# A change to a kernel

A Trainium2 kernel in Tile. Each change is traced through the code before it is run; then its result is given, and at the end why.

## The inputs

From the reference program:

~~~python
D_MODEL = 1024
BATCH = 1
SEQ = 512
DEPTH = 1
D_RNN = 1280
RNN_BLOCKS = 10
RNN_BW = D_RNN // RNN_BLOCKS
CONV_W = 4
LRU_C = 8.0
N_HEADS = 8
HEAD_DIM = 128
D_ATT = N_HEADS * HEAD_DIM
KV_RANK = 256
IDX_HEADS = 8
IDX_DIM = 64
TOPK_MAX = 256
Q_BLOCK = 128
IDX_SCALE = IDX_DIM ** -0.5 * IDX_HEADS ** -0.5
ATT_SCALE = HEAD_DIM ** -0.5
N_GROUPS = 4
EXP_PER_GROUP = 8
N_EXPERTS = N_GROUPS * EXP_PER_GROUP
TOP_K_INNER = 2
D_EXPERT = 512
MOE_BLOCK = 128
N_BRANCH = 2
EPS = 1e-6
SPLITS = (D_RNN, D_RNN, D_ATT, KV_RANK, IDX_HEADS * IDX_DIM, IDX_DIM, IDX_HEADS, N_BRANCH * D_MODEL)
D_IN = sum(SPLITS)
DEPTH_2 = 2
GRID_W = 64
NA_HEADS = 8
NA_HEAD_DIM = 64
NA_WIDTH = NA_HEADS * NA_HEAD_DIM
NA_WIN_ROWS = 8
NA_WIN_COLS = 16
NA_COL_BLOCK = NA_WIN_COLS
NA_KEY_COL_BLOCK = 2 * NA_WIN_COLS
DIFF_HEADS = 4
DIFF_HEAD_DIM = 64
DIFF_QK_WIDTH = DIFF_HEADS * 2 * DIFF_HEAD_DIM
DIFF_V_WIDTH = DIFF_HEADS * 2 * DIFF_HEAD_DIM
MLA_HEADS = 8
MLA_NOPE_DIM = 64
MLA_V_DIM = 64
def setup_inputs(seed=0):
    out = dict(first_inputs(seed))
    for name, value in second_inputs(seed + 1).items():
        if name != "x":
            out[name + "_2"] = value
    return out
def setup_inputs(seed=0):
    import zlib
    import numpy as np
    out = dict(_drawn_inputs(seed))
    spreads = {}
    factors = {'b_mod': 3.206,
     'norm1_g': 5.235,
     'conv_b': 6.79,
     'b_rg_a': 8.0,
     'b_rg_x': 8.0,
     'kv_norm_g': 8.0,
     'norm2_g': 7.306,
     'b_group': 7.373,
     'b_expert': 8.0,
     'final_g': 5.48,
     'b_gate_2': 8.0,
     'na_rpb_2': 8.0,
     'diff_lambda_2': 6.224,
     'diff_subln_g_2': 8.0,
     'mla_q_norm_g_2': 8.0,
     'mla_kv_norm_g_2': 8.0,
     'w_mla_qb_2': 5.013,
     'w_mla_kvb_2': 2.988}
    for name, (base, spread) in spreads.items():
        noise = np.random.default_rng([zlib.crc32(name.encode()), seed]).standard_normal(out[name].shape)
        drawn = base * np.exp(spread * noise) if base else spread * noise
        out[name] = __import__('jax').numpy.asarray(drawn.astype(out[name].dtype))
    for name, factor in factors.items():
        out[name] = (out[name] * factor).astype(out[name].dtype)
    return out
~~~

## The kernel

This version passes the check below. Parts that the changes do not touch are left out, as marked.

~~~python
import math
from contextlib import ExitStack
import numpy as np
import concourse.bass as bass
import concourse.tile as tile
from concourse import mybir
from concourse.bass import ds
F32 = mybir.dt.float32
F32R = mybir.dt.float32r
BF16 = mybir.dt.bfloat16
I32 = mybir.dt.int32
AF = mybir.ActivationFunctionType
OP = mybir.AluOpType
AX = mybir.AxisListType.X
PSUM = bass.MemoryType.PSUM
DRAM = bass.MemoryType.DRAM
# ... lines 17 to 22 left out
def constants():
# ... lines 24 to 37 left out
    for name, rot in (("rope8", 16), ("rope16", 32)):
# ... lines 39 to 41 left out
        cs = np.stack([np.cos(ang), np.sin(ang)], 0).astype(np.float32)
        c[name] = np.ascontiguousarray(cs.transpose(2, 0, 1, 3))
    m = np.zeros((128, 4, 32), np.float32)
    for n in range(4):
        ks = min(max(16 * n - 8, 0), 32)
        for q in range(128):
            qc = 16 * n + q // 8
            ws = min(max(qc - 8, 0), 48)
# ... lines 50 to 53 left out
def build(ctx, tc, I, out, dbg=None):
    nc = tc.nc
    V, S, G, PE = nc.vector, nc.scalar, nc.gpsimd, nc.tensor
    cp = ctx.enter_context(tc.tile_pool(name="cp", bufs=1))
    sb = ctx.enter_context(tc.tile_pool(name="sb", bufs=1))
    pp = ctx.enter_context(tc.tile_pool(name="pp", bufs=1, space=PSUM))
    dr = ctx.enter_context(tc.tile_pool(name="dr", bufs=1, space=DRAM))
    load = nc.sync.dma_start
    NB = dict(PG=24, PT=6, SG=5, SA=7, LO=4, RAW=3, WH=3, WL=3, SM=24)
    uid = [0]
    def t_(shape, dt, tag, name):
        uid[0] += 1
        return sb.tile(shape, dt, tag=tag, bufs=NB[tag], name=f"{name}_{uid[0]}")
    def pg(name, dt=F32R, shape=(128, 2, 512)):
        return t_(list(shape), dt, "PG", name)
    def pt_(name, dt=F32R, shape=(128, 2, 512)):
        return t_(list(shape), dt, "PT", name)
    def weave(*streams):
        live = [[g, n, 0] for g, n in streams]
# ... lines 73 to 96 left out
    def sa(name, w=512, dt=F32):
        return t_([128, w], dt, "SA", name)
    def sm(name, w, dt=F32):
        return t_([128, w], dt, "SM", name)
# ... lines 101 to 103 left out
    def trp(name):
        return mmp(name, "tr")
    def const(name, shape, dt=F32):
        return cp.tile(list(shape), dt, name=name)
    def f(ap):
        return ap.bitcast(F32)
    def split(hi, lo, src, eng=None):
        S.copy(hi, src)
        (eng or V).tensor_tensor(lo, src, f(hi), OP.subtract)
# ... lines 113 to 130 left out
    def columns(specs, tag):
        rows = t_([128, 128], F32, "SG", f"rows{tag}")
# ... lines 133 to 138 left out
        ps = trp(f"rowst{tag}")
# ... lines 140 to 243 left out
        lo = t_([128, 2, 512], F32R, "LO", name)
# ... lines 245 to 254 left out
    class FM:
        def __init__(self, W, xs, base, end, eng=None):
# ... lines 257 to 273 left out
        def early(self, cols, name="fm"):
            o = []
            for fm, c0 in cols:
                o0 = fm.fetch(c0)
                hi = t_([128, 8, 128], F32R, "WH", "wh")
# ... lines 279 to 285 left out
        def tile(self, c0, w=128, name="fm"):
            o = self.fetch(c0)
            ps = mmp(name)
            kt = len(self.xs)
            for (k0, g), raw in zip(self.kgs, self.raws):
                hi = t_([128, g, w], F32R, "WH", "wh")
                lo = t_([128, g, w], F32R, "WL", "wl")
                split(hi, lo, raw[:, :, o:o + w], self.eng)
                xs = self.xs[k0:k0 + g]
                mmk(ps[0:w, :], [((hi[:, k], lo[:, k]), (x[:, 0], x[:, 1])) for k, x in enumerate(xs)],
                    k0 == 0, k0 + g == kt)
            return ps
    class TM:
        def __init__(self, kt, W, c0, n, name="tm", lead=0, tail=0):
# ... lines 300 to 314 left out
        def piece(self, p, page=None):
            k0, k1, g1 = p
            raw = self.fetch(k0)
            if page is not None:
                hi, lo = page("wh"), page("wl")
            else:
                hi = t_([128, g1, self.n], F32R, "WH", "wh")
# ... lines 322 to 324 left out
        def prepare(self):
            if self.first is None:
                self.first = [self.piece(p) for p in self.pieces[:self.lead]]
            return self
        def run(self, xs, evac, nxt=None):
            n, kt = self.n, self.kt
            pss = [None] * 4
            def products(i, k, g, hi, lo):
                if pss[i] is None:
                    pss[i] = mmp(f"{self.name}{i}")
                tk = slice(i * 128, (i + 1) * 128)
# ... lines 336 to 357 left out
    def dense_tm_g(xs, W, c0, n, evac, name="tm", **k):
        yield from TM(len(xs), W, c0, n, name, **k).run(xs, evac)
    def lagging(gen, later, lag=1):
        for _ in gen:
# ... lines 362 to 366 left out
        for _ in dense_tm_g(*a, **k):
# ... lines 368 to 380 left out
    for i in range(4):
        sq = t_([128, 1024], F32, "WH", "sq")
        ms = sm("ms", 1)
        S.activation(sq, xt[i], AF.Square, accum_out=ms)
        V.tensor_scalar(ms, ms, 1.0 / 1024, 1e-6, OP.mult, OP.add)
        S.activation(xt[i], xt[i], AF.Copy, scale=rsqrt(ms, 1))
# ... lines 387 to 392 left out
    def mod_weights(j):
        raws = []
        k0 = 0
        while k0 < 8:
            big = PLAN[j][k0 // 2]
            g = 4 if big else 2
            raw = t_([128, g, 2, 256], F32, "RAW" if big else "PT", "raw")
# ... lines 400 to 405 left out
    def index_weights(j):
        raw = pg("qiw", F32)
# ... lines 408 to 420 left out
        ps = trp("modc")
# ... lines 422 to 437 left out
    def index_queries(j, raw):
        hi = t_([128, 2, 512], F32R, "WH", "wh")
        lo = t_([128, 2, 512], F32R, "WL", "wl")
        split(hi, lo, raw, G)
        for m in range(4):
            cs = slice(m * 128, m * 128 + 128)
# ... lines 444 to 464 left out
        S.activation(c, ps, AF.Copy, scale=r)
# ... lines 466 to 469 left out
    ps = fm.tile(4352, 72)
# ... lines 471 to 476 left out
    ps = trp("wit")
# ... lines 478 to 548 left out
    def rg_first(b, keep):
# ... lines 550 to 553 left out
        wh, wl = w2[:, 0], w2[:, 1]
        split(wh, wl, wr)
        ps = fmx.tile(128 * b)
        y = sa("xc")
        S.activation(y, ps, AF.Identity, bias=col["conv_b"][:, b:b + 1], scale=col["conv_w"][:, 30 + b:31 + b])
# ... lines 559 to 564 left out
    def rg_gates(b, w2, xc, y, keep):
        wh, wl = w2[:, 0], w2[:, 1]
# ... lines 567 to 572 left out
        S.activation(t, pr, AF.Sigmoid, bias=col["b_rg_a"][:, b:b + 1])
        S.activation(gx, pi, AF.Sigmoid, bias=col["b_rg_x"][:, b:b + 1])
        G.tensor_tensor(gx, gx, y, OP.mult)
        keep.append((b, t, gx))
    def rg_decay(keep):
# ... lines 578 to 589 left out
        ys = []
# ... lines 591 to 602 left out
        ps = fmg.tile(1280 + 128 * b)
        g2 = sg("g2")
        S.activation(g2, ps, AF.Square, scale=math.sqrt(0.044715))
        V.scalar_tensor_tensor(g2, g2, 1.0, ps, OP.add, OP.mult)
        S.activation(g2, g2, AF.Tanh, scale=math.sqrt(2.0 / math.pi))
# ... lines 608 to 612 left out
    def rg_lru():
        prev = []
        for g in range(6):
# ... lines 616 to 627 left out
            if g < 5:
                prev = rg_decay(keep)
# ... lines 630 to 645 left out
    def mod_rows(m0, m1):
        for m in range(m0, m1):
            a = pt_("macc", F32, (128, 1024))
            c0 = 2048 + m * 1024
            for k in range(8):
                raw = pg("raw", F32, (128, 1024))
# ... lines 652 to 658 left out
            for hf in range(2):
                cs = slice(hf * 512, hf * 512 + 512)
# ... lines 661 to 698 left out
    for l in range(2):
# ... lines 700 to 704 left out
        ls = const(f"ls{l}", [128, 2])
        V.tensor_reduce(ls, lp.rearrange("p (a b) -> p a b", a=2), AX, OP.add)
        exp_small(ls, ls, 2)
        nlam = const(f"nlam{l}", [128, 1])
# ... lines 709 to 711 left out
        sgc = const(f"sgc{l}", [128, 1])
# ... lines 713 to 716 left out
    def queries(h):
        ps = fmq.tile(2560 + 128 * h)
        p = pg("qT")
        split(p[:, 0], p[:, 1], ps)
        qT[h] = p
    def gate_b():
        for d in range(10, 16):
            gate(d)
            yield
    att = []
    kv = {}
    def latent_kv(g):
        raw = t_([128, 2, 2, 256], F32, "RAW", "raw")
        for n, nm in enumerate(("w_uk", "w_uv")):
            load(raw[:, n], I[nm][0].rearrange("(k p) h d -> p k (h d)", p=128)[:, :, g * 256:g * 256 + 256])
        hi = t_([128, 2, 2, 256], F32R, "WH", "wh")
        lo = t_([128, 2, 2, 256], F32R, "WL", "wl")
        split(hi, lo, raw)
        kps, vps = [], []
        for hh in range(2):
            ps = mmp("ak")
            ks = slice(hh * 128, (hh + 1) * 128)
            mmk(ps, [((hi[:, 0, k, ks], lo[:, 0, k, ks]), (cT[k][:, 0], cT[k][:, 1])) for k in range(2)], True, True)
            p = pg("kP")
            split(p[:, 0], p[:, 1], ps)
            kps.append(p)
        for u in range(2):
            ps = mmp("av")
            for m in range(2):
                tk = slice((2 * u + m) * 128, (2 * u + m + 1) * 128)
                mmk(ps[:, m * 256:(m + 1) * 256], [((cT[k][:, 0, tk], cT[k][:, 1, tk]), (hi[:, 1, k], lo[:, 1, k]))
                                                   for k in range(2)], True, True)
            p = pg("vP")
            split(p[:, 0], p[:, 1], ps)
# ... lines 751 to 753 left out
    def att_score(h, i):
# ... lines 755 to 763 left out
        ps = trp("as")
        tk = slice(i * 128, (i + 1) * 128)
        mm3(ps[:, 0:n], (q[:, 0, tk], q[:, 1, tk]), (kP[:, 0, 0:n], kP[:, 1, 0:n]), True, True)
        if i % 2 == 0:
            Pr["bm"] = t_([128, 2, 512], F32, "LO", "bm")
# ... lines 769 to 771 left out
        mx = sm("mx", 1)
        V.tensor_reduce(mx, bm, AX, OP.max)
        V.tensor_scalar(mx, mx, -1.0, -SHIFT, OP.mult, OP.add)
        su = sm("su", 1)
        S.activation(bm, bm, AF.Sigmoid, bias=mx, accum_out=su)
# ... lines 777 to 779 left out
    def att_out(h, j):
        n = 512 - 128 * j
        b = trp("apt")
        for i in range(j, 4):
            PE.transpose(b[:, (i - j) * 128:(i - j + 1) * 128], Pr[h, i][:, j * 128:(j + 1) * 128], ident)
        pt = pt_("pt")
        split(pt[:, 0, 0:n], pt[:, 1, 0:n], b[:, 0:n])
        return lambda: att_products(h, j, pt)
    def att_products(h, j, pt):
# ... lines 789 to 792 left out
        hd = slice((h % 2) * 128, (h % 2) * 128 + 128)
        mm3(po[:, j * 128:512], (vP[j][:, 0, hd], vP[j][:, 1, hd]), (pt[:, 0, 0:n], pt[:, 1, 0:n]), j == 0, j == 3)
        if j == 3:
            p = pg("att")
            split(p[:, 0], p[:, 1], po)
# ... lines 798 to 801 left out
    for d in range(8):
        ps = fmb.tile(128 * d)
# ... lines 804 to 808 left out
        G.tensor_tensor(v, v, a, OP.add)
        p = pg("mT")
        hi, lo = (p[:, n].rearrange("p (c r) -> p r c", r=8) for n in range(2))
        split(hi, lo, v.rearrange("p (r c) -> p r c", r=8))
        mT.append(p)
    def row(name, src):
        t = pg(name, F32, (128, 1024))
        load(t, src.partition_broadcast(128))
        return t
    g1R = row("g1R", mod_d[0])
    carved = [None, 1024]
    def carve(name, shape, dt=F32):
        n = int(np.prod(shape[1:]))
        if carved[1] + n > 1024:
            carved[0], carved[1] = carve_pages.pop(0), 0
        a = carved[0][:, carved[1]:carved[1] + n]
        carved[1] += n
        if len(shape) == 3:
            a = a.rearrange("p (a b) -> p a b", b=shape[2])
        elif len(shape) == 4:
            a = a.rearrange("p (a b c) -> p a b c", b=shape[2], c=shape[3])
        return a if dt == F32 else a.bitcast(dt)
# ... lines 831 to 840 stand in the diff
        h1.append(x)
    iota = carve("iota", [128, 128])
    load(iota, I["k_iota"])
    aid = const("aid", [128, 4, 2])
    load(aid, I["k_aid"])
    trif = sg("trif", 128)
    load(trif, I["k_tri"])
    tri = const("tri", [128, 128], BF16)
    V.tensor_copy(tri, trif)
    oneb = const("oneb", [128, 128], BF16)
    V.memset(oneb, 1.0)
    sh2R = row("sh2R", mod_d[1])
    sc2R = row("sc2R", mod_d[2])
    u2_d = dr.tile([512, 1024], F32, name="u2_d")
    wge = t_([128, 8, 36], F32, "SG", "wge")
    load(wge[:, :, 0:4], I["w_group"][0].rearrange("(k p) n -> p k n", p=128))
    load(wge[:, :, 4:36], I["w_expert"][0].rearrange("(k p) n -> p k n", p=128))
    wgh = t_([128, 8, 36], F32R, "SG", "wgh")
    wgl = t_([128, 8, 36], F32R, "SG", "wgl")
    split_sb(wgh, wgl, wge)
    bge = const("bge", [36, 1])
# ... lines 862 to 866 left out
    def ev_mix(hf):
        cs = slice(hf * 512, hf * 512 + 512)
        def ev(i, ps):
            t = sg("mixt")
            V.tensor_tensor(t, ps, g1R[:, cs], OP.mult)
            V.tensor_tensor(h1[i][hf], h1[i][hf], t, OP.add)
            sts[i] = bn_part(h1[i][hf], sts.get(i), hf, 2)
            if hf == 0:
                hss[i] = pt_("u2", F32, (128, 1024))
            G.tensor_tensor(hss[i][:, cs], h1[i][hf], sc2R[:, cs], OP.mult)
            if hf:
                modulated(i)
        return ev
    def modulated(i):
        r = rms_of(bn_done(sts[i]), 1e-6)
        u = hss[i]
        for hf in range(2):
            cs = slice(hf * 512, hf * 512 + 512)
            V.scalar_tensor_tensor(u[:, cs], u[:, cs], r, sh2R[:, cs], OP.mult, OP.add)
        later.append(lambda: logits(i, u))
    def logits(i, u):
# ... lines 888 to 890 left out
        for q in range(2):
            b = trp("u2t")
            for k in range(4):
                PE.transpose(b[:, k * 128:(k + 1) * 128], u[:, (4 * q + k) * 128:(4 * q + k + 1) * 128], ident)
            p = pt_("u2T")
            split(p[:, 0], p[:, 1], b)
            for k in range(4):
                cs = slice(k * 128, k * 128 + 128)
                ks.append(((wgh[:, 4 * q + k], wgl[:, 4 * q + k]), (p[:, 0, cs], p[:, 1, cs])))
        mmk(lg[0:36, i * 128:(i + 1) * 128], ks, True, True)
    for hf in range(2):
        lagging(dense_tm_g(mT, I["w_out"][0], hf * 512, 512, ev_mix(hf), "mix", tail=3 * hf), later, 2)
    rio = carve("rio", [128, 32])
    V.tensor_scalar(rio, iota[:, 0:32], -1.0, 32.0, OP.mult, OP.add)
    lgs = sg("lgs")
    S.activation(lgs[0:36, :], lg[0:36, :], AF.Identity, bias=bge)
    ps = trp("lgt")
    for i in range(4):
        PE.transpose(ps[:, i * 36:(i + 1) * 36], lgs[0:36, i * 128:(i + 1) * 128], ident[0:36, 0:36])
    lt = carve("lt", [128, 4, 36])
    V.tensor_copy(lt, ps[:, 0:144].rearrange("p (i n) -> p i n", n=36))
    def bc(ap, n):
        return ap.unsqueeze(2).to_broadcast([128, 4, n])
    def br(ap, n):
        return ap.unsqueeze(1).to_broadcast([128, 4, n])
    def first_max(vals, n, name, oh):
        mx = carve(name + "m", [128, 4])
        V.tensor_reduce(mx, vals, AX, OP.max)
        V.tensor_tensor(oh, vals, bc(mx, n), OP.is_equal)
# ... lines 920 to 922 left out
        V.tensor_tensor(oh, oh, bc(ix, n), OP.is_equal)
# ... lines 924 to 930 left out
    V.tensor_tensor(es.rearrange("p i (g e) -> p i g e", g=4), lt[:, :, 4:36].rearrange("p i (g e) -> p i g e", g=4),
                    pen.unsqueeze(3).to_broadcast([128, 4, 4, 8]), OP.add)
# ... lines 933 to 936 left out
    ob = const("ob", [128, 4, 32], BF16)
    V.tensor_tensor(ob, oh[:, :, 0], oh[:, :, 1], OP.add)
    ps = trp("rank")
    for i in range(4):
        for k in range(i + 1):
            PE.matmul(ps[:, i * 32:(i + 1) * 32], tri if k == i else oneb, ob[:, k], start=k == 0, stop=k == i)
    for k in range(4):
        PE.matmul(ps[:, 128:160], oneb, ob[:, k], start=k == 0, stop=k == 3)
    cnt = const("cnt", [128, 1])
    V.tensor_reduce(cnt, ps[:, 128:160], AX, OP.max)
    cnti = const("cnti", [128, 1], I32)
    V.tensor_copy(cnti, cnt)
    rank = const("rank", [128, 4, 2])
    rt = sg("rt", 256).rearrange("p (i j n) -> p i j n", i=4, j=2)
    V.tensor_tensor(rt, oh, ps[:, 0:128].rearrange("p (i n) -> p i n", n=32).unsqueeze(2).to_broadcast([128, 4, 2, 32]), OP.mult)
    V.tensor_reduce(rank, rt, AX, OP.add)
    pay = const("pay", [128, 4, 2, 32], F32R)
    payg = const("payg", [128, 4, 2, 64], F32R)
    for j in range(2):
        V.tensor_tensor(pay[:, :, j], oh[:, :, j], bc(aid[:, :, j], 32), OP.mult)
    CAP = 64
    slot_tiles = [(const(f"tok{n}", [128, w], I32), const(f"ids{n}", [128, w], I32), const(f"gts{n}", [128, w]))
                  for n, w in enumerate((16, 32))]
    def halves(dst, src, paired):
# ... lines 961 to 963 left out
        return [(dst[0:CAP], s2[0:CAP, 0]), (dst[CAP:128], s2[CAP:128, 1])]
    def slots(tiles, base, paired):
        tok, ids, gt = tiles
# ... lines 967 to 970 left out
        R = pt_("R", F32R, (128, 8, 128))
        n = CAP if paired else 128
        for o in range(0, 128, n):
            V.tensor_tensor(R[:, :, o:o + n], iota[:, 0:n].unsqueeze(1).to_broadcast([128, 8, n]),
                            rb.rearrange("p i j -> p (i j)").unsqueeze(2).to_broadcast([128, 8, n]), OP.is_equal)
        ps = trp("slots")
        for m in range(8):
            PE.matmul(ps[:, 0:32], R[:, m], pay[:, m // 2, m % 2], start=m == 0, stop=m == 7)
        a = ps[:, 0:32]
        z = sg("sz", 32)
        V.tensor_scalar(z, a, 0.0, 1000000.0, OP.is_equal, OP.mult)
        V.scalar_tensor_tensor(z, z, -1.0, a, OP.add, OP.add)
        for d, s in halves(ids, z, paired):
            V.tensor_copy(d, s)
        V.tensor_scalar(tok, ids, 1, None, OP.logical_shift_right)
        def gates():
            ps = trp("slotg")
            for m in range(8):
                PE.matmul(ps[:, 0:64], R[:, m], payg[:, m // 2, m % 2], start=m == 0, stop=m == 7)
# ... lines 990 to 994 left out
        return tok, ids, gt, gates
    tok0, ids0, gt0, gates0 = slots(slot_tiles[0], 0, True)
    ge = carve("ge", [128, 4, 4])
    V.tensor_tensor(ge, gl, bc(gm, 4), OP.subtract)
    S.activation(ge, ge, AF.Sigmoid, bias=shiftc)
# ... lines 1000 to 1010 left out
    for j in range(2):
        S.activation(gate[:, :, j], ex, AF.Sigmoid, scale=1.0 - 2 * j)
        V.tensor_tensor(gate[:, :, j], gate[:, :, j], gw, OP.mult)
    gth = const("gth", [128, 4, 2], F32R)
    gtl = const("gtl", [128, 4, 2], F32R)
# ... lines 1016 to 1020 left out
    def normalizer(gcol, bcol, gvec, bvec, dst):
        gR = row("lng", gvec)
        bR = row("lnb", bvec)
        pages = []
        def norm(i, v, mv, var, later=None):
            r, nm = ln_stat(mv, var)
            if gcol is None:
                eng = V if i == 3 else G
                for cs in (slice(0, 512), slice(512, 1024)):
                    S.activation(v[:, cs], v[:, cs], AF.Identity, bias=nm, scale=r)
                    eng.tensor_tensor(v[:, cs], v[:, cs], gR[:, cs], OP.mult)
                    eng.tensor_tensor(v[:, cs], v[:, cs], bR[:, cs], OP.add)
                    load(dst(i)[:, :, cs], v[:, cs])
                return
            S.activation(v, v, AF.Identity, bias=nm, scale=r)
            if later is None:
# ... lines 1037 to 1039 left out
        def turn(i, v):
            if not pages:
                pages.extend(pg("xT") for _ in range(8))
            tk = slice(i * 128, (i + 1) * 128)
            for q in range(2):
                b = trp("xt")
                s = sg("xs")
                for k in range(4):
                    PE.transpose(b[:, k * 128:(k + 1) * 128], v[:, (4 * q + k) * 128:(4 * q + k + 1) * 128], ident)
                for k in range(4):
                    kk, c = 4 * q + k, slice(k * 128, k * 128 + 128)
                    S.activation(s[:, c], b[:, c], AF.Identity, bias=bcol[:, kk:kk + 1], scale=gcol[:, kk:kk + 1])
                    split(pages[kk][:, 0, tk], pages[kk][:, 1, tk], s[:, c])
            G.tensor_tensor(v, v, gR, OP.mult)
            G.tensor_tensor(v, v, bR, OP.add)
            load(dst(i), v)
        return norm, pages
    def with_eps(mv, eps):
        v = sm("bvr", 1)
        V.tensor_scalar(v, mv[:, 1:2], eps, None, OP.add)
# ... lines 1060 to 1066 stand in the diff
        G.memset(x, 0.0)
# ... lines 1068 to 1082 stand in the diff
        xl = pt_("xl", F32R, (128, 8, 128))
        for q in range(2):
            b = trp("xgt")
            for k in range(4):
                PE.transpose(b[:, k * 128:(k + 1) * 128], xg[:, (4 * q + k) * 128:(4 * q + k + 1) * 128], ident)
            split(xh[:, 4 * q:4 * q + 4], xl[:, 4 * q:4 * q + 4], b.rearrange("p (k n) -> p k n", n=128))
        return xh, xl
    def expert_in(W1, W3, xh, xl):
        pss = []
        for W in (W1, W3):
            ps = mmp("e1")
# ... lines 1094 to 1107 stand in the diff
        hp = pt_("hp")
        split(hp[:, 0], hp[:, 1], b)
        py = [mmp("e2") for _ in range(2)]
# ... lines 1111 to 1128 stand in the diff
        xT = pt_("xx", F32, (128, 8, 128))
        cols = xg.rearrange("p (a j) -> p j a", j=8)
        for q in range(2):
            b = trp("xgt")
            for k in range(4):
                PE.transpose(b[:, k * 128:(k + 1) * 128], cols[:, 4 * q + k], ident)
            (V.tensor_copy if q else S.copy)(xT[:, 4 * q:4 * q + 4].rearrange("p k n -> p (k n)"), b)
        return xT
    def both(ps, lhs, rhs, start, stop):
# ... lines 1138 to 1144 stand in the diff
            ps = mmp("e1")
            for q in range(4):
                ws = []
                for h in range(2):
                    raw = t_([128, 2, 512], F32, ("PG", "PG", "WH", "WL")[q], "w13")
                    load(raw, W[h][:, 2 * q:2 * q + 2])
# ... lines 1151 to 1159 stand in the diff
            PE.transpose(b[:, k * 128:(k + 1) * 128], cols[:, k], ident)
# ... lines 1161 to 1203 stand in the diff
        with tc.If(most > base):
            tok, ids, gt, gates = slots(slot_tiles[1], base, False)
            gates()
# ... lines 1207 to 1224 stand in the diff
        V.tensor_scalar(mx, mx, -scale, -SHIFT, OP.mult, OP.add)
        su = sm("su", 1)
        S.activation(dst, ps, AF.Sigmoid, bias=mx, scale=scale, accum_out=su)
        V.reciprocal(su, su)
        return su
    def p_transposed(Ps, j, name):
        b = trp(name)
        for i in range(4):
            PE.transpose(b[:, i * 128:(i + 1) * 128], Ps[i][:, j * 128:(j + 1) * 128], ident)
        p = pt_("pt")
        split(p[:, 0], p[:, 1], b)
        return p
    def rope_rows(t, sl, half, tab, nh, i0, ni):
        x1 = t[:, :, :, sl:sl + half]
        x2 = t[:, :, :, sl + half:sl + 2 * half]
        cs = tab[:, 0, i0:i0 + ni].unsqueeze(2).to_broadcast([128, ni, nh, half])
        sn = tab[:, 1, i0:i0 + ni].unsqueeze(2).to_broadcast([128, ni, nh, half])
# ... lines 1242 to 1245 left out
        V.tensor_tensor(x1, x1, cs, OP.mult)
        V.tensor_tensor(x1, x1, tmp[0], OP.subtract)
        V.tensor_tensor(x2, x2, cs, OP.mult)
        V.tensor_tensor(x2, x2, tmp[1], OP.add)
    def layer(l, xT, nav_tm, x_in, x_mid, x_out):
        w_in2 = I["w_in_2"][l]
        m_d = dr.tile([8, 128, 512], F32, name=f"m_d{l}")
        t_d = dr.tile([24, 128, 512], F32, name=f"t_d{l}")
        fq = FM(w_in2, xT, 0, 512)
        fk = FM(w_in2, xT, 512, 1024)
# ... lines 1256 to 1262 left out
        def ev_nav(i, ps):
            p = pg("nav")
            split(p[:, 0], p[:, 1], ps)
            nav[i * 128] = p
        for _ in nav_tm.run(xT, ev_nav):
            pass
        for o in (64, 192, 320):
            p = pg("nav")
# ... lines 1271 to 1275 left out
        def na_score(u, _):
            h, n2 = u // 2, u % 2
            if n2 == 0:
                if h % 2 == 0:
                    na_qk(h // 2)
                nP["bt"] = sa("nab")
# ... lines 1282 to 1284 left out
            ps = trp("nas")
            ps3 = ps.rearrange("p (n r c) -> p n r c", n=2, r=8)
            s = sa("nasm")
            s3 = s.rearrange("p (n r c) -> p n r c", n=2, r=8)
            for m in range(2):
                n = 2 * n2 + m
                ks = min(max(16 * n - 8, 0), 32)
                tk = slice(n * 128, n * 128 + 128)
                mm_stacked(ps3[:, m], q, kv[:, :, ks:ks + 32], h % 2, tk)
                off = (16, 8, 8, 0)[n]
                bv = bt.rearrange("p (r c) -> p r c", c=64)[:, :, off:off + 32]
                G.tensor_tensor(s3[:, m], bv, colmask[:, n].unsqueeze(1).to_broadcast([128, 8, 32]), OP.add)
            V.scalar_tensor_tensor(s, ps, 0.125, s, OP.mult, OP.add)
            mx = sm("mx2", 2)
            V.tensor_reduce(mx, s.rearrange("p (n k) -> p n k", n=2), AX, OP.max)
            V.tensor_scalar(mx, mx, -1.0, -SHIFT, OP.mult, OP.add)
            su = sm("su2", 2)
            for m in range(2):
                S.activation(s[:, m * 256:(m + 1) * 256], s[:, m * 256:(m + 1) * 256], AF.Sigmoid,
                             bias=mx[:, m:m + 1], accum_out=su[:, m:m + 1])
            V.reciprocal(su, su)
            P = sa("naP")
# ... lines 1307 to 1310 left out
        def na_av(u, _):
            b = trp("napt")
            for c in range(4):
                PE.transpose(b[:, c * 128:(c + 1) * 128], nP[u][:, c * 128:(c + 1) * 128], ident)
            pt = pt_("napt")
            split(pt[:, 0], pt[:, 1], b)
            return lambda: na_products(u, pt)
        def na_products(u, pt):
            h, n2 = u // 2, u % 2
            hc = slice(h * 64, h * 64 + 64)
# ... lines 1321 to 1330 left out
            if n2:
                if h % 2 == 0:
                    nP["of"] = sa("naof")
                of = nP["of"]
                S.copy(of[64 * (h % 2):64 * (h % 2) + 64], po[0:64])
                if h % 2:
                    p = pg("na_out")
                    split_sb(p[:, 0], p[:, 1], of)
                    na_out.append(p)
        fgs = [FM(w_in2, xT, 3744 + 1024 * b, 3744 + 1024 * (b + 1)) for b in range(3)]
# ... lines 1341 to 1346 left out
        def gates(b, dst, ds_=range(8)):
            for d in ds_:
                load(t_d[dst + d], gate(b, d))
                yield
        def branch(b, xs, src, mT=None):
            fb = FM(I["w_branch_2"][l, b], xs, 0, 1024)
# ... lines 1353 to 1393 left out
        def df_score(h, i):
            q, kk = qk[0][h], qk[1][h]
            tk = slice(i * 128, (i + 1) * 128)
# ... lines 1397 to 1412 left out
        def df_products(h, j, pt):
# ... lines 1414 to 1418 left out
            if j == 3:
                sq = sa("dfsq")
# ... lines 1421 to 1473 left out
        def mla_kv():
# ... lines 1475 to 1477 left out
            for tt in (1, 0):
                raw = t_([128, 2, 8, 64], F32, "RAW", "raw")
                for k in range(2):
                    load(raw[:, k], wkv[:, k, tt])
                hi = t_([128, 2, 512], F32R, "WH", "wh")
                lo = t_([128, 2, 512], F32R, "WL", "wl")
                split(hi, lo, raw.rearrange("p k h d -> p k (h d)"))
                for i in range(4):
                    ps = mmp("mkv")
                    tk = slice(i * 128, (i + 1) * 128)
                    for k in range(2):
                        if tt:
                            mm3(ps, (ckT[k][:, 0, tk], ckT[k][:, 1, tk]), (hi[:, k], lo[:, k]), k == 0, k == 1)
                        else:
                            mm3(ps, (hi[:, k, tk], lo[:, k, tk]), (ckT[k][:, 0], ckT[k][:, 1]), k == 0, k == 1)
                    if tt:
                        p = pg("mv", shape=(128, 8, 2, 64))
                        split(p[:, :, 0], p[:, :, 1], ps.rearrange("p (h d) -> p h d", d=64))
                        lat["mv"].append(p)
                    else:
                        p = pg("kf")
                        split(p[:, 0], p[:, 1], ps)
                        lat["kf"].append(p)
                yield
        def mla_q(hg):
            qbs = [pg("qb", F32, (128, 2, 384)) for _ in range(2)]
# ... lines 1504 to 1506 left out
            yield from dense_tm_g(lat["cqT"], I["w_mla_qb_2"][l], hg * 384, 384, ev_qb, "qb")
# ... lines 1508 to 1510 left out
            yield
        mla_out = []
        mP = {}
        def mla_qk(h):
            krP, kf4, qb = lat["krP"], lat["kf"], lat["qb", h // 4]
            b = trp("qbt")
            for j in range(4):
                PE.transpose(b[0:96, j * 128:(j + 1) * 128], qb[j][:, (h % 4) * 96:(h % 4 + 1) * 96], ident)
            q = pt_("mq")
            split(q[0:96, 0], q[0:96, 1], b[0:96])
            kk = pt_("mk")
# ... lines 1522 to 1524 left out
        def mla_score(h, i):
# ... lines 1526 to 1530 left out
            tk = slice(i * 128, (i + 1) * 128)
            ps = mmp("ms")
            mm3(ps, (q[0:96, 0, tk], q[0:96, 1, tk]), (kk[0:96, 0], kk[0:96, 1]), True, True)
            if i % 2 == 0:
                mP["e"] = t_([128, 2, 512], F32, "LO", "me")
            e = mP["e"][:, i % 2]
            su = softmax_row(ps, 96.0 ** -0.5, e)
            if i % 2:
                S.activation(e, e, AF.Copy, scale=su)
# ... lines 1540 to 1545 left out
        def mla_products(h, j, pt):
# ... lines 1547 to 1549 left out
            def small():
                PE.matmul(po[0:64], mv[j][:, h, 0], pt[:, 1], start=False, stop=False)
            if j:
                small()
            PE.matmul(po, mv[j][:, h].rearrange("p s d -> p (s d)"), pt[:, 0], start=j == 0, stop=j == 3)
            if j == 0:
                small()
            if j == 3:
                if h % 2 == 0:
                    mP["of"] = sa("mof")
# ... lines 1560 to 1564 left out
                if h % 2:
                    p = pg("mla_out")
# ... lines 1567 to 1570 left out
        for _ in df_project():
            pass
# ... lines 1573 to 1576 left out
        for _ in branch(2, mla_out, 8, mT):
            pass
        def residual(xs, W, src, name, norm, nxt=None):
            vs, sts, later = [], {}, []
            for i in range(4):
                v = pg("res", F32, (128, 1024))
                load(v, src[i * 128:(i + 1) * 128, :])
                vs.append(v)
            for hf in range(2):
                cs = slice(hf * 512, hf * 512 + 512)
                def ev(i, ps, cs=cs, hf=hf):
                    v = vs[i]
                    V.scalar_tensor_tensor(v[:, cs], v[:, cs], ALPHA, ps, OP.mult, OP.add)
                    sts[i] = bn_part(v[:, cs], sts.get(i), hf, 2)
                    if hf:
                        mv = bn_done(sts[i])
                        norm(i, v, mv, with_eps(mv, 1e-5), later)
                tm = TM(len(xs), W, hf * 512, 512, name, tail=4 * hf)
                lagging(tm.run(xs, ev, nxt if hf else None), later)
            return tm.next
        norm, xT = normalizer(col["ln1_g"][:, 8 * l:8 * l + 8], col["ln1_b"][:, 8 * l:8 * l + 8], I["ln1_g_2"][l], I["ln1_b_2"][l], rows_of(x_mid))
        residual(mT, I["w_out_2"][l], x_in, "mix2", norm)
        fgt = FM(I["w_ffn_in_2"][l], xT, 0, D_FF)
        fup = FM(I["w_ffn_in_2"][l], xT, D_FF, 2 * D_FF)
        hid = []
        first = fgt.early([(fgt, 0), (fup, D_FF), (fgt, 128)])
        for j in range(22):
            pgt = first.pop(0) if j < 2 else fgt.tile(128 * j)
            s = sg("ffs")
            S.activation(s, pgt, AF.Tanh, scale=0.5)
            V.scalar_tensor_tensor(s, s, 1.0, pgt, OP.add, OP.mult)
            pup = first.pop(0) if j < 1 else fup.tile(D_FF + 128 * j)
            V.scalar_tensor_tensor(s, s, 0.5, pup, OP.mult, OP.mult)
            p = (pg if j < 16 else pt_)("hid")
            split_sb(p[:, 0], p[:, 1], s)
            hid.append(p)
        norm, xT = normalizer(*((col["ln2_g"], col["ln2_b"]) if l == 0 else (None, None)), I["ln2_g_2"][l], I["ln2_b_2"][l], x_out)
        if l == 0:
# ... lines 1615 to 1636 stand in the diff
        V.tensor_scalar(v, ms, 1e-5 / 1024, 1e-11, OP.mult, OP.add)
        V.tensor_tensor(v, v, mv[:, 1:2], OP.add)
        norm(i, a, mv, v)
    xT, nav_tm = layer(0, xT, nav_tm, xres[0], xres[1], rows_of(xres[2]))
    o4 = out.rearrange("o (r c) d -> c (o r) d", r=8)
    layer(1, xT, nav_tm, xres[2], xres[3], lambda i: o4[16 * i:16 * i + 16])
_NAMES = ['x', 'c', 'w_mod', 'b_mod', 'norm1_g', 'w_in', 'conv_w', 'conv_b', 'w_rg_a', 'b_rg_a', 'w_rg_x', 'b_rg_x',
          'lru_lambda', 'kv_norm_g', 'w_uk', 'w_uv', 'w_rnn_out', 'w_att_out', 'w_out', 'norm2_g', 'w_group', 'b_group',
          'w_expert', 'b_expert', 'moe_w1', 'moe_w3', 'moe_w2', 'final_g', 'ln_in_g_2', 'ln_in_b_2', 'w_in_2', 'b_gate_2',
          'na_rpb_2', 'diff_lambda_2', 'diff_subln_g_2', 'mla_q_norm_g_2', 'mla_kv_norm_g_2', 'w_mla_qb_2',
          'w_mla_kvb_2', 'w_branch_2', 'w_out_2', 'ln1_g_2', 'ln1_b_2', 'w_ffn_in_2', 'w_ffn_out_2', 'ln2_g_2', 'ln2_b_2']
def kernel(**inputs):
    import concourse.bacc as _bacc
    from concourse.bass_utils import run_bass_kernel_spmd as _run
    nc = _bacc.Bacc("TRN2", target_bir_lowering=False, num_devices=1, dynamic_dma_scratch_size=4096)
    arrays, aps = {}, {}
    def add(key, a):
        a = np.ascontiguousarray(a)
# ... lines 1655 to 1665 left out
~~~

## The check

Each version is built for the chip and then run in the instruction-level simulator with its race detector on. The run must end, and the outputs must be finite and agree with the reference within bounds. A version can fail by a data race, a semaphore race, a deadlock, NaN or inf, wrong values, a read of memory that it has not written, or a refusal by the build. The simulator fills memory that was never written with NaN and refuses most reads of bytes that still belong to an earlier tile. Tile gives a tile its slot at its first write; tiles of one tag take their slots in the order in which the code first writes them, while other ready work may be reordered; a deadlock over slots is found when the kernel is built. The race detector takes semaphore waits and drains, with what follows from them, as order. Queue order serves between TensorE's matmuls and transposes, except in the row-tile case below; on another engine it does not order a compute instruction's write after an earlier compute instruction's read, whatever the distance. It also counts as data races, when nothing orders them, two engines on one PSUM bank and 32-partition quadrant, reads included; two matmuls from different row tiles of one tiling mode into one bank and quadrant; and two Pool instructions in which different Q7 cores both read or both write the same 16 partitions, the cores being counted from each operand's start partition. A wait on an engine's compute instruction covers its earlier compute instructions. Most reads of SBUF or PSUM bytes last written under another tensor's name are refused, padding included.

## Change 1, to the kernel above

~~~diff
--- before.py
+++ after.py
@@ -831,10 +831,11 @@
     carve_pages = [pg("carve", F32, (128, 1024))]
     for p in carve_pages:
         G.memset(p[:, 0:1], 0.0)
-    h1 = []
+    h1, h1t = [], []
     xv = I["x"][0].rearrange("(r c) d -> c r d", r=8)
     for i in range(4):
         x = t_([128, 2, 512], F32, "LO", "h1")
+        h1t.append(x.rearrange("p t n -> p (t n)"))
         x = [x[:, hf] for hf in range(2)]
         for hf in range(2):
             load(x[hf], xv[16 * i:16 * i + 16, :, hf * 512:hf * 512 + 512])
@@ -1060,7 +1061,6 @@
         return v
     def rows_of(t):
         return lambda i: t[i * 128:(i + 1) * 128, :]
-    Y_d = dr.tile([1024, 1024], F32, name="Y_d")
     NG = 2
     xgs = [pg("xg", F32, (128, 1024)) for _ in range(NG)]
     for x in xgs:
@@ -1068,15 +1068,38 @@
     def gather(tokc, xg):
         G.indirect_dma_start(out=xg, out_offset=None, in_=u2_d[:, :],
                              in_offset=bass.IndirectOffsetOnAxis(ap=tokc, axis=0), bounds_check=511, oob_is_err=False)
-    def scatter(y, idc):
-        G.indirect_dma_start(out=Y_d[:, :], out_offset=bass.IndirectOffsetOnAxis(ap=idc, axis=0), in_=y,
-                             in_offset=None, bounds_check=1023, oob_is_err=False)
     def hidden(p1, p3):
         hd = sg("hid")
         S.activation(hd, p1, AF.Tanh, scale=0.5)
         V.scalar_tensor_tensor(hd, hd, 1.0, p1, OP.add, OP.mult)
         V.scalar_tensor_tensor(hd, hd, 0.5, p3, OP.mult, OP.mult)
         return hd
+    def token_rows(tok, out):
+        V.tensor_copy(out[:, 0], tok)
+        for i in range(1, 4):
+            V.tensor_scalar(out[:, i], out[:, 0], -128.0 * i, None, OP.add)
+    def outputs(py, gtc, rows):
+        place = sa("place", 512, F32R)
+        V.tensor_tensor(place.rearrange("p (i n) -> p i n", n=128), iota[:, 0:128].unsqueeze(1).to_broadcast([128, 4, 128]),
+                        rows.unsqueeze(2).to_broadcast([128, 4, 128]), OP.is_equal)
+        y = pt_("y", F32, (128, 1024))
+        yh = pt_("yh", F32R, (128, 1024))
+        yl = pt_("yl", F32R, (128, 1024))
+        for m in range(2):
+            cs = slice(m * 512, m * 512 + 512)
+            V.scalar_tensor_tensor(y[:, cs], py[m], gtc, g2R[:, cs], OP.mult, OP.mult)
+            split(yh[:, cs], yl[:, cs], y[:, cs])
+        def combine():
+            for i in range(4):
+                for m in range(2):
+                    cs = slice(m * 512, m * 512 + 512)
+                    ps = trp("cmb")
+                    pl = place[:, i * 128:(i + 1) * 128]
+                    PE.matmul(ps, pl, yl[:, cs], start=True, stop=False)
+                    PE.matmul(ps, pl, yh[:, cs], start=False, stop=True)
+                    V.tensor_tensor(h1[i][m], h1[i][m], ps, OP.add)
+                    yield
+        return combine()
     def tokens(tokc, xg):
         gather(tokc, xg)
         xh = pt_("xh", F32R, (128, 8, 128))
@@ -1094,14 +1117,14 @@
             for q in range(4):
                 raw = pg("w13", F32)
                 load(raw, W[q * 256:(q + 1) * 256, :].rearrange("(k p) n -> p k n", p=128))
-                hi = t_([128, 2, 512], F32R, "WH", "wh")
-                lo = t_([128, 2, 512], F32R, "WL", "wl")
+                hi = pg("wh")
+                lo = pg("wl")
                 split(hi, lo, raw)
                 mmk(ps, [((xh[:, 2 * q + k], xl[:, 2 * q + k]), (hi[:, k], lo[:, k])) for k in range(2)],
                     q == 0, q == 3)
             pss.append(ps)
         return hidden(*pss)
-    def expert_out(hd, W2, idc, gtc):
+    def expert_out(hd, W2):
         b = trp("hdt")
         for k in range(4):
             PE.transpose(b[:, k * 128:(k + 1) * 128], hd[:, k * 128:(k + 1) * 128], ident)
@@ -1111,18 +1134,14 @@
         for k in range(4):
             raw = pg("w2r", F32, (128, 1024))
             load(raw, W2[k * 128:(k + 1) * 128, :])
-            hi = t_([128, 1024], F32R, "WH", "wh")
-            lo = t_([128, 1024], F32R, "WL", "wl")
+            hi = pg("wh", F32R, (128, 1024))
+            lo = pg("wl", F32R, (128, 1024))
             split(hi, lo, raw)
             for m in range(2):
                 cs = slice(m * 512, m * 512 + 512)
                 ks = slice(k * 128, k * 128 + 128)
                 mm3(py[m], (hp[:, 0, ks], hp[:, 1, ks]), (hi[:, cs], lo[:, cs]), k == 0, k == 3)
-        y = pt_("y", F32, (128, 1024))
-        for m in range(2):
-            S.activation(y[:, m * 512:m * 512 + 512], py[m], AF.Copy, scale=gtc)
-        G.tensor_tensor(y, y, g2R, OP.mult)
-        scatter(y, idc)
+        return py
     def pair_tokens(j):
         xg = xgs[j % NG]
         gather(tok0[:, j:j + 1], xg)
@@ -1138,7 +1157,7 @@
         for h in range(2):
             hs = slice(CAP * h, CAP * h + CAP)
             PE.matmul(ps[hs], lhs[:, hs], rhs[h], start=start, stop=stop)
-    def pair_in(j, xT):
+    def pair_in(j, xT, beside):
         pss = []
         for nm in ("moe_w1", "moe_w3"):
             W = [I[nm][0, 2 * j + h].rearrange("(p a) n -> p a n", a=8) for h in range(2)]
@@ -1151,9 +1170,19 @@
                     ws.append(raw)
                 for k in range(2):
                     both(ps, xT[:, 2 * q + k], [w[:, k] for w in ws], q + k == 0, q + k == 4)
+                next(beside, None)
             pss.append(ps)
         return hidden(*pss)
-    def pair_out(j, hd, last):
+    def pair_loads(j):
+        W = [I["moe_w2"][0, 2 * j + h].rearrange("(p a) n -> p a n", a=4) for h in range(2)]
+        ws = []
+        for k in range(4):
+            for h in range(2):
+                raw = pg("w2r", F32, (128, 1024))
+                load(raw, W[h][:, k])
+                ws.append(raw)
+        return ws
+    def pair_out(j, hd, ws):
         b = trp("hdt")
         cols = hd.rearrange("p (a j) -> p j a", j=4)
         for k in range(4):
@@ -1161,43 +1190,15 @@
         hp = sg("hp")
         S.copy(hp, b)
         py = [mmp("e2") for _ in range(2)]
-        W = [I["moe_w2"][0, 2 * j + h].rearrange("(p a) n -> p a n", a=4) for h in range(2)]
         for k in range(4):
-            ws = []
-            for h in range(2):
-                raw = pg("w2r", F32, (128, 1024))
-                load(raw, W[h][:, k])
-                ws.append(raw)
             for m in range(2):
                 cs = slice(m * 512, m * 512 + 512)
-                both(py[m], hp[:, k * 128:k * 128 + 128], [w[:, cs] for w in ws], k == 0, k == 3)
-        y = pt_("y", F32, (128, 1024))
-        gtc = gt0[:, j:j + 1]
-        for m in range(2):
-            cs = slice(m * 512, m * 512 + 512)
-            if last:
-                V.scalar_tensor_tensor(y[:, cs], py[m], gtc, g2R[:, cs], OP.mult, OP.mult)
-            else:
-                S.activation(y[:, cs], py[m], AF.Copy, scale=gtc)
-        if not last:
-            G.tensor_tensor(y, y, g2R, OP.mult)
-        scatter(y, ids0[:, j:j + 1])
+                both(py[m], hp[:, k * 128:k * 128 + 128], [w[:, cs] for w in ws[2 * k:2 * k + 2]], k == 0, k == 3)
+        return outputs(py, gt0[:, j:j + 1], rows0[:, :, j])
     def nav_weights(l):
         return TM(8, I["w_in_2"][l], 1024, 512, "nav", lead=3)
     g2R = row("g2R", mod_d[3])
-    Yv = Y_d.rearrange("(t j) d -> t j d", j=2)
     xres = [dr.tile([512, 1024], F32, name=f"xres{n}") for n in range(4)]
-    prev = None
-    xs = pair_tokens(0)
-    for j in range(17):
-        hd = None
-        if j < 16:
-            hd = pair_in(j, xs)
-        if j < 15:
-            xs = pair_tokens(j + 1)
-        if prev is not None:
-            pair_out(j - 1, prev, j == 16)
-        prev = hd
     most = nc.values_load(cnti[0:1, 0:1], min_val=0, max_val=512,
                           skip_runtime_bounds_check_because="a count of at most 512 tokens")
     def more(base):
@@ -1207,18 +1208,43 @@
             with tc.For_i(0, 32, 1) as e:
                 tk = sm("tkc", 1, I32)
                 V.tensor_copy(tk, tok[:, ds(e, 1)])
-                ic = sm("idc", 1, I32)
-                V.tensor_copy(ic, ids[:, ds(e, 1)])
                 gc = sm("gtc", 1)
                 V.tensor_copy(gc, gt[:, ds(e, 1)])
+                rows = sm("tkr", 4).rearrange("p (i n) -> p i n", n=1)
+                token_rows(tk, rows)
                 def w(nm):
                     return I[nm][0, ds(e, 1)].rearrange("o k n -> (o k) n")
                 hd = expert_in(w("moe_w1"), w("moe_w3"), *tokens(tk, xgs[0]))
-                expert_out(hd, w("moe_w2"), ic, gc)
+                for _ in outputs(expert_out(hd, w("moe_w2")), gc, rows[:, :, 0]):
+                    pass
             if base + 128 < T:
                 more(base + 128)
-    nav_tm = nav_weights(0)
-    more(CAP)
+    rows0 = const("rows0", [128, 4, 16])
+    token_rows(tok0, rows0)
+    nav_tm = None
+    beside = iter(())
+    prev = None
+    xs = pair_tokens(0)
+    for j in range(17):
+        hd = None
+        if j < 16:
+            hd = pair_in(j, xs, beside)
+        if j < 15:
+            xs = pair_tokens(j + 1)
+        if prev is not None:
+            for _ in beside:
+                pass
+            ws = pair_loads(j - 1)
+            if j == 16:
+                fgR = row("fgR", I["final_g"])
+                nav_tm = nav_weights(0)
+            beside = pair_out(j - 1, prev, ws)
+            if j == 16:
+                more(CAP)
+        prev = hd
+    nav_tm.prepare()
+    for _ in beside:
+        pass
     def softmax_row(ps, scale, dst, n=512):
         mx = sm("mx", 1)
         V.tensor_reduce(mx, ps, AX, OP.max)
@@ -1615,22 +1641,12 @@
             return xT, residual(hid, I["w_ffn_out_2"][l], x_mid, "ffo", norm, nxt=lambda: nav_weights(1))
         residual(hid, I["w_ffn_out_2"][l], x_mid, "ffo", norm)
     lat0 = {}
-    nav_tm.prepare()
-    ys = [[pg("yy", F32, (128, 1024)) for _ in range(2)] for _ in range(4)]
-    for i in range(4):
-        for j in range(2):
-            load(ys[i][j], Yv[128 * i:128 * i + 128, j])
-        if i == 0:
-            fgR = row("fgR", I["final_g"])
     norm, xT = normalizer(col["ln_in_g"], col["ln_in_b"], I["ln_in_g_2"], I["ln_in_b_2"], rows_of(xres[0]))
     for i in range(4):
-        y = ys[i]
-        a = y[0]
-        (G if i else V).tensor_tensor(a, a, y[1], OP.add)
-        for hf in range(2):
-            V.tensor_tensor(a[:, hf * 512:hf * 512 + 512], a[:, hf * 512:hf * 512 + 512], h1[i][hf], OP.add)
+        a = h1t[i]
         ms = sm("ssq", 1)
-        S.activation(y[1], a, AF.Square, accum_out=ms)
+        sq = pt_("sq", F32, (128, 1024))
+        S.activation(sq, a, AF.Square, accum_out=ms)
         V.tensor_tensor(a, a, fgR, OP.mult)
         mv = bn(a, 1024)
         v = sm("msq", 1)
~~~

### Trace

1. The hunks, in order.
- `h1t` keeps a flat [128,1024] view of each `h1` tile (tag LO, 4 bufs).
- `Y_d` and `scatter` go. New `token_rows` and `outputs` use `place` (SA), `y`, `yh`, `yl` (PT) and `cmb` (PSUM "tr").
- `expert_in` and `expert_out` take `hi` and `lo` from PG instead of WH and WL; `expert_out` returns `py`.
- `pair_in` advances `beside` once per (weight, q). `pair_loads` splits out eight PG loads.
- `pair_out` ends in `outputs`.
- The pair loop moves below `more`. `more(CAP)` is now called at j == 16, between `pair_out` and the final drain.
- The tail reads `h1t[i]` in place and takes `sq` from PT.

2. Does `place` pick the right rows? `tok = ids >> 1`. An empty slot has `z = (1e6 - 1) + 0`, so ids = 999999 and tok = 499999. `token_rows` writes tok - 128·i, exact in fp32. `place[p,i,n] = (n == tok[p] - 128 i)`. `PE.matmul(ps, pl, yl[:, cs])` gives ps[n] = sum over slots p with token 128 i + n of y[p]. The old tail added `Yv[128*i : 128*i+128, j]` to `h1[i]`, so the token order matches. An empty slot has an all-zero row in `place`. Its `y` row comes from `xgs`, set by `G.memset(x, 0.0)` or by an earlier gather, so it is finite and 0·y adds 0. A token with both experts in one pair holds two slots, p < 64 and p ≥ 64, and the matmul sums them as `a + y[1]` did. The arithmetic holds.

3. Writers before readers. `rows0` is [128,4,16] and `tok0` is [128,16]; `token_rows(tok0, rows0)` runs after `slots`. `rows0[:, :, j]` is [128,4], broadcast to [128,4,128]. `g2R` is assigned before the loop that calls `outputs`. `fgR` and `nav_tm` are set at j == 16. `gt0` is written by `gates0`, whose call lies in lines left out (1016 to 1020 at the latest place printed before the old loop).

4. Operand legality. `V.scalar_tensor_tensor(y[:, cs], py[m], gtc, g2R[:, cs], ...)` has one PSUM input. `V.tensor_tensor(h1[i][m], h1[i][m], ps, OP.add)` also has one. Both matmul operands are F32R, `place` written as F32R by DVE and `yh`, `yl` by `split`. Each `cmb` group opens with `start=True` over a whole 512-column bank, so no stale bits count. Tile orders the repeated writes to `h1`.

5. The interleave on the main path. At j = 0 and j = 1 `beside` is empty. At j = 1 `beside = pair_out(0)`. At j = 2 `pair_in` makes 2 × 4 = 8 `next` calls, and `combine` has 4 × 2 = 8 yields, so it is used up there. At j = 16 `pair_in` is skipped and `for _ in beside` drains combine(14). Then combine(15) is built, with all 8 steps left until after `more(CAP)`. Each `cmb` tile is read by the DVE add right after its two matmuls, so the "tr" tag turns over; its buf count is left out.

6. PT slots (6) in the pair loop. In trip j the live PT tiles are xT(j), yh(j-2) and yl(j-2) during `pair_in`, then xT(j+1). `pair_out(j-1)` adds y, yh, yl. Its writes come after the readers of xT(j) and of combine(j-2) in program order, so those can be released. What must coexist is xT(j+1), y, yh, yl: 4 of 6. `R` of the first `slots` call is released after `gates0`. The main loop fits.

7. PT slots inside `more(CAP)`. The new fact is that `yh(15)` and `yl(15)` are written before the `If` and last read by the drain after it. An `If` block is scheduled as a unit, so those two slots stay held through it, leaving 4. Inside:
- `R` from `slots(slot_tiles[1], ...)`, last read in `gates()`, before the loop.
- `xh`, `xl` in `tokens`, last read in `expert_in`.
- `hp` in `expert_out`, last read by the `mm3` into `py`.
- `y`, `yh`, `yl` in `outputs`.
By lifetime the peak is xh, xl, then hp, then y, yh, yl together: 3, plus 2 held = 5 of 6. With `R` still held it is 6 of 6, provided xh, xl and hp are released inside the body. Their readers all precede the first write of `y`, so no cycle forms. The nested `more(base + 128)` starts after the loop ends and repeats the count. Old body: xh, xl, hp, y with nothing held. The margin has shrunk to between zero and one slot, yet the count closes.

8. Why did `hi` and `lo` leave WH and WL? `nav_tm = nav_weights(0)` only constructs; `prepare()` comes after `more`, and takes three WH and three WL pieces (`lead=3`, bufs 3). Those follow the `If`, so WH and WL are free inside it either way. Whether the `TM` constructor fetches RAW tiles is in lines left out.

9. PG slots (24) inside the `If`. Held across it: the carve page (`iota`), `g2R`, `fgR`, two `xgs`: 5. The eight `ws` are released by `pair_out`'s matmuls before the `If`. Inside the loop each step needs raw, hi, lo, released after its matmuls, 12 steps for 36 tiles in turn. 19 free slots cover that. In the pair loop `pair_loads` needs all 8 pages at once, plus 4 held; 12 of 24 suffices.

10. SA (7): `place(15)` is held across the `If`, and one `place` lives in the body: 2. PSUM: `py(15)` is read by `outputs` eagerly, before the `If`, so no bank is held through it.

11. LO (4): all four slots hold `h1`. `lo = t_(..., "LO")` at line 244, where `layer` reaches it, and `mP["e"]` come later. The tail now keeps `h1t[i]` until `load(dst(i), v)` in `turn`, which is reached inside the same loop before `layer(0, ...)`. `turn` uses SG, PG and "tr", and `split`, not LO. Lines 1037 to 1039 and `bn` are left out. `turn` needs 8 `xT` pages, with the eight `ys` pages gone, so PG is looser than before.

12. Updates of `h1` in the branch. If `most > 64` the loop adds 32 experts' overflow into `h1`; combine(15) adds afterwards. Addition order changes only rounding. If the branch is skipped, `h1` is already fully written by the loads and `ev_mix`. No uninitialised `Y_d` row can be read any more. With `scatter` removed, the waits on `Y_d` are lost, and it has no reader left. The tail's `sq` is written whole by the Square and never read.

13. Weighing. No step shows a certain fault. The riskiest new access is the PT demand inside the `If` with `yh(15)` and `yl(15)` pinned; `PT=6` against a peak of 5, or 6 with `R`, closes it. A slot deadlock at build is the remaining possibility, with PSUM "tr" counts unseen. The forecast is a pass.

Verdict before the run: it passes the check (chance of passing: 62 in 100).

### Result

The version deadlocked.

~~~text
DeadlockException: Deadlock detected!
Tile wh_2139_9815 (needed by I-9817, InstTensorCopy from kernel.py::111) is waiting for a slot of tag 'WH' of pool 'sb' (bufs=3); all of that tag's slots are held by wh_2063_9441, wh_2065_9445, wh_2067_9449.
Tile raw_2165_9962 (needed by I-9963, InstDMACopy from kernel.py::271) is waiting for a slot of tag 'RAW' of pool 'sb' (bufs=3); all of that tag's slots are held by raw_1782_8303, raw_2148_9864, raw_2154_9905.
Tile w13_1805_8414 (needed by I-8341, BassTileConditionalBlock from kernel.py::1205) is waiting for a slot of tag 'PG' of pool 'sb' (bufs=24); only 4 of that tag's slots are held (by carve_960_4968, fgR_1780_8299, g2R_1059_5629, xg_1057_5625), but this control-flow block can't start until as many are free as its body uses.
If the tiles on a line above must be live at the same time, raise bufs= for their tag or give some of them another tag.
  line 1678, in kernel: with tile.TileContext(nc) as tc, ExitStack() as ctx:
~~~

## Trying a fix

The PG line of the message is the root. The conditional block cannot start: four pages are held, 20 of 24 are free, and its body asks for more. Step 9 let pages turn over, but a block claims its demand beforehand. `expert_in` runs eight weight steps and `expert_out` four; the change moved `hi` and `lo` to PG, so 12 pages became 36, and splits can run ahead of their matmuls. The WH and RAW lines are likely later work behind the block. Putting `hi` and `lo` back in WH and WL leaves 12 PG tiles per trip and keeps the new combine. With the body writing WH and WL again, the tiles of `prepare()`, first written later in the code, take their slots after the body's. The same slip threatens PT: `yh`, `yl` stay pinned across the block, so the last drain belongs before it.

~~~diff
--- before.py
+++ after.py
@@ -1118,6 +1118,6 @@
                 raw = pg("w13", F32)
                 load(raw, W[q * 256:(q + 1) * 256, :].rearrange("(k p) n -> p k n", p=128))
-                hi = pg("wh")
-                lo = pg("wl")
+                hi = t_([128, 2, 512], F32R, "WH", "wh")
+                lo = t_([128, 2, 512], F32R, "WL", "wl")
                 split(hi, lo, raw)
                 mmk(ps, [((xh[:, 2 * q + k], xl[:, 2 * q + k]), (hi[:, k], lo[:, k])) for k in range(2)],
@@ -1135,6 +1135,6 @@
             raw = pg("w2r", F32, (128, 1024))
             load(raw, W2[k * 128:(k + 1) * 128, :])
-            hi = pg("wh", F32R, (128, 1024))
-            lo = pg("wl", F32R, (128, 1024))
+            hi = t_([128, 1024], F32R, "WH", "wh")
+            lo = t_([128, 1024], F32R, "WL", "wl")
             split(hi, lo, raw)
             for m in range(2):
@@ -1241,9 +1241,9 @@
             beside = pair_out(j - 1, prev, ws)
             if j == 16:
+                for _ in beside:
+                    pass
                 more(CAP)
         prev = hd
     nav_tm.prepare()
-    for _ in beside:
-        pass
     def softmax_row(ps, scale, dst, n=512):
         mx = sm("mx", 1)
~~~

The body now takes 12 PG tiles per trip against 20 free, and WH and WL are used as in the passing kernel, with `prepare()` still after the block. Draining first frees `yh`, `yl` and `place`, so no PT page of the last pair crosses the block. The body still has `y`, `yh` and `yl` where the old one had only `y`; a PT demand that meets another held tile, or a fault in the tail that the deadlock hid, is the remaining risk. Chance of passing: 80 in 100.

The patched version deadlocked.

~~~text
DeadlockException: Deadlock detected!
Tile raw_2154_9905 (needed by I-9906, InstDMACopy from kernel.py::271) is waiting for a slot of tag 'RAW' of pool 'sb' (bufs=3); all of that tag's slots are held by raw_1781_8301, raw_1782_8303, raw_2148_9864.
Tile w13_1813_8446 (needed by I-8373, BassTileConditionalBlock from kernel.py::1205) is waiting for a slot of tag 'PG' of pool 'sb' (bufs=24); only 4 of that tag's slots are held (by carve_960_4968, fgR_1780_8299, g2R_1059_5629, xg_1057_5625), but this control-flow block can't start until as many are free as its body uses.
If the tiles on a line above must be live at the same time, raise bufs= for their tag or give some of them another tag.
  line 1678, in kernel: with tile.TileContext(nc) as tc, ExitStack() as ctx:
~~~

### A second try, on top of the first

The first try's cause was wrong: with `hi` and `lo` back in WH and WL the same PG line stands, four pages held and 20 of 24 free. So the page count per trip does not decide. The passing kernel held three of these pages at its block, `carve`, `g2R` and `xg`, all of which the body reads, and 21 free pages served. Likely the body's pages cycle through whatever those three leave, 21, which must then all be free. The fourth, `fgR`, is read only in the tail; the change moved its `row` load before `more(CAP)`, leaving 20. A repair loads it after the block. `hi` and `lo` go back to PG, as changed. By the same rule the drain stays before the block: `yh` and `yl` would withhold two of six PT slots the body may claim.

~~~diff
--- before.py
+++ after.py
@@ -1118,6 +1118,6 @@
                 raw = pg("w13", F32)
                 load(raw, W[q * 256:(q + 1) * 256, :].rearrange("(k p) n -> p k n", p=128))
-                hi = t_([128, 2, 512], F32R, "WH", "wh")
-                lo = t_([128, 2, 512], F32R, "WL", "wl")
+                hi = pg("wh")
+                lo = pg("wl")
                 split(hi, lo, raw)
                 mmk(ps, [((xh[:, 2 * q + k], xl[:, 2 * q + k]), (hi[:, k], lo[:, k])) for k in range(2)],
@@ -1135,6 +1135,6 @@
             raw = pg("w2r", F32, (128, 1024))
             load(raw, W2[k * 128:(k + 1) * 128, :])
-            hi = t_([128, 1024], F32R, "WH", "wh")
-            lo = t_([128, 1024], F32R, "WL", "wl")
+            hi = pg("wh", F32R, (128, 1024))
+            lo = pg("wl", F32R, (128, 1024))
             split(hi, lo, raw)
             for m in range(2):
@@ -1237,5 +1237,4 @@
             ws = pair_loads(j - 1)
             if j == 16:
-                fgR = row("fgR", I["final_g"])
                 nav_tm = nav_weights(0)
             beside = pair_out(j - 1, prev, ws)
@@ -1245,4 +1244,5 @@
                 more(CAP)
         prev = hd
+    fgR = row("fgR", I["final_g"])
     nav_tm.prepare()
     def softmax_row(ps, scale, dst, n=512):
~~~

With `fgR` loaded after the block, only `carve`, `g2R` and `xg` hold PG pages there, as in the passing kernel, so 21 are free. The body's steps need three pages at a time and can turn over within that. `yh`, `yl` and `place` are released before the block. What remains is a body demand that is not capped by what the three leave, since `hi` and `lo` share PG, or a later fault that the deadlock hid. Chance of passing: 77 in 100.

The patched version passed the check.

The run shows that `hi` and `lo` may stay in PG once `fgR` is loaded after the block, with the drain before it; the patched version was not run on a chip. The patch cures the fault for the check and keeps the retag. The earlier drain was never tested alone, nor was the move of `fgR` without it; the patch gives up the last combine after the block and the early load of `fgR`. The first try's "12 PG tiles per trip against 20 free" counted one expert loop, whereas the block also holds the nested `more(base + 128)`, whose depth depends on `T`, set in lines left out. How the builder counts the demand remains an inference.

## Why change 1 failed

The rule comes from the message: as it puts it, a control-flow block can't start until as many slots of a tag are free as its body uses; the runs suggest that this is at most all the slots of the tag, less those that tiles which the body itself uses already hold. The tile count alone does not set that demand: 12 PG tiles per trip of the expert loop were refused, and 36 passed once one page fewer was held. Before the change, `fgR = row("fgR", I["final_g"])` stood after `more(CAP)`, among the `yy` loads, so a page that only the tail reads did not cross the block. In the change its printed reader, `V.tensor_tensor(a, a, fgR, OP.mult)`, works on `h1`, which the block also updates, so the page could not come free before the block ran.

On a chip. The build stops while the instructions are being ordered, so no program exists and nothing reaches a chip.

The trace in hindsight. Step 9 went wrong: "19 free slots cover that." It assumed that slots turn over inside an `If` as in straight-line code, with no demand at entry. It listed `fgR` among the pages held across the block but did not ask whether the body reads it. Its held count was also off: the message lists 4, not 5, since `xgs[1]` is last read before the block, so 20 were free.

Step 7 used the same kind of lifetime peak ("5 of 6") for PT, and step 10 for SA, where `yh(15)`, `yl(15)` and `place(15)` are likewise not read by the body. Whether they would stall it was not run, because both tries drained `beside` before `more(CAP)`. Step 13 therefore ranked PT first, where the message names PG.

Step 8's "WH and WL are free inside it either way" does not fit the first message either: it lists all three WH slots as held while the block still waited to start. The body of that version takes no WH tile, so this did not stop the block.

To carry over. When a change keeps a tile live across a `tc.If`, ask for each tag that the body uses whether the body itself reads that tile. A tile that only later code reads may hold a slot that the block needs free at entry, and the body's peak lifetime overlap does not show that the rest will do. Here one page too many stopped the block; loading it after the block cured that. The rule that the body may claim whatever its own outside tiles leave is inferred from the runs.
